# A change to a kernel

A Trainium2 kernel in Tile. Each change is traced through the code before it is run; then its result is given, and at the end why.

## The inputs

From the reference program:

~~~python
D_MODEL = 1024
BATCH = 1
SEQ = 256
DEPTH = 2
HEAD_DIM = 64
MOBA_HEADS = D_MODEL // (2 * HEAD_DIM)
NSA_HEADS = D_MODEL // (2 * HEAD_DIM)
NSA_KV_GROUPS = 2
NSA_HPG = NSA_HEADS // NSA_KV_GROUPS
MOBA_BLOCK = 256
MOBA_TOPK = 3
CMP_LEN = 32
CMP_STRIDE = 16
SLC_BLOCK = 64
SLC_TOPN = 16
WINDOW = 512
Q_CHUNK = 128
RMS_EPS = 1e-6
NEG = -1e9
FORCE_BONUS = 1e4
MOBA_W = MOBA_HEADS * HEAD_DIM
NSA_W = NSA_HEADS * HEAD_DIM
KV_W = NSA_KV_GROUPS * HEAD_DIM
SPLITS = [MOBA_W] * 4 + [NSA_W] + [KV_W] * 6 + [3 * NSA_HEADS] + [NSA_W]
D_IN = sum(SPLITS)
kernel_name = "hybrid_moba_nsa_sandwich_adaln"
_drawn_inputs = setup_inputs
def setup_inputs(seed: int = 0) -> dict:
    key = jax.random.key(seed)
    ks = jax.random.split(key, 16)
    L, D, dh = DEPTH, D_MODEL, HEAD_DIM
    nrm = lambda k, shape, s: jax.random.normal(k, shape, jnp.float32) * s
    return {
        "x": nrm(ks[0], (BATCH, SEQ, D), 1.0),
        "c": nrm(ks[1], (BATCH, D), 1.0),
        "w_ada": nrm(ks[2], (L, D, 3 * D), D ** -0.5),
        "b_ada": nrm(ks[3], (L, 3 * D), 0.01),
        "g_pre": 1.0 + nrm(ks[4], (L, D), 0.1),
        "g_post": 1.0 + nrm(ks[5], (L, D), 0.1),
        "w_in": nrm(ks[6], (L, D, D_IN), D ** -0.5),
        "w_out": nrm(ks[7], (L, D, D), D ** -0.5),
        "pe_k": nrm(ks[8], (L, CMP_LEN, dh), 0.1),
        "pe_v": nrm(ks[9], (L, CMP_LEN, dh), 0.1),
        "w_ck1": nrm(ks[10], (L, CMP_LEN * dh, dh), (CMP_LEN * dh) ** -0.5),
        "w_ck2": nrm(ks[11], (L, dh, dh), dh ** -0.5),
        "w_cv1": nrm(ks[12], (L, CMP_LEN * dh, dh), (CMP_LEN * dh) ** -0.5),
        "w_cv2": nrm(ks[13], (L, dh, dh), dh ** -0.5),
    }
def setup_inputs(seed=0):
    import zlib
    import numpy as np
    out = dict(_drawn_inputs(seed))
    spreads = {}
    factors = {'b_ada': 3.149, 'pe_k': 8.0}
    for name, (base, spread) in spreads.items():
        noise = np.random.default_rng([zlib.crc32(name.encode()), seed]).standard_normal(out[name].shape)
        drawn = base * np.exp(spread * noise) if base else spread * noise
        out[name] = __import__('jax').numpy.asarray(drawn.astype(out[name].dtype))
    for name, factor in factors.items():
        out[name] = (out[name] * factor).astype(out[name].dtype)
    return out
~~~

## The kernel

This version passes the check below.

~~~python
import numpy as np
import concourse.bacc as bacc
import concourse.bass as bass
import concourse.tile as tile
from concourse import mybir
from concourse.bass_utils import run_bass_kernel_spmd
from concourse.masks import make_identity
F32 = mybir.dt.float32
F32R = mybir.dt.float32r
BF16 = mybir.dt.bfloat16
AF = mybir.ActivationFunctionType
OP = mybir.AluOpType
AX = mybir.AxisListType
PSUM = bass.MemoryType.PSUM
P = 128
S = 256
D = 1024
NT = S // P
KK = D // P
HD = 64
NH = 8
NG = 2
NBLK = 4
T_PAD = 16
CMP_LEN = 32
CMP_STRIDE = 16
NEG = -1e9
EPS = 1e-6
SLOPES = [2.0 ** (-(h + 1)) for h in range(NH)]
O_QM, O_KM, O_VM, O_ZM = 0, 512, 1024, 1536
O_QN = 2048
O_KC, O_VC, O_KS, O_VS, O_KW, O_VW = 2560, 2688, 2816, 2944, 3072, 3200
O_GL = 3328
O_ZN = 3352
D_IN = 3864
UNIT = 1024
STAGES = [(0, 1), (1, 1), (2, 2), (4, 2), (6, 2)]
HIGH_ENGINE = (1, 2, 2, 1, 1)
ON_VECTOR = (0, 0, 2, 2)
ADA_AT = [((1, 1), 2, 3), ((0, 0, 2, 2), 2, 3), ((6, 6), 6, 6), ((2, 5), 5, 6)]
WARM = (1, 13, 6)
PLAN = """
0zn1 0cmp0 0cmp1 0vm0 0nsa0 0nsa3 0km0 0km1 0nsa2 0nsa1 0zm0 0wo0 0gate0 0qm0 0gate1 0gate2
0qm1 0moba1 0next0 0next1:p 0moba0:s 0zm1:d 0next2 0moba2 0moba3:v 0next3 0wo1 0next4 0out0
0post0 1h0 0out1 0post1 1V00:d 1h1 1V10 0na 1A0 1V01:d 1C:d 1V11 1A1 1K:d 1Q0 1Q1 1cmp0
1cmp1 1zn1 1nsa2 1zn0 1nsa0:s 1qm0 1nsa1:t 1qm1 1gate0 1km1:d 1km0 1zm0 1nsa3:v 1moba0:tv
1moba1:tv 1gate1 1zm1 1moba2 1moba3:s 1gate2 1wo0 1wo1 1out0 1post0 1out1 1post1
""".split()
NAMES = ["x", "c", "w_ada", "b_ada", "g_pre", "g_post", "w_in", "w_out",
         "pe_k", "pe_v", "w_ck1", "w_ck2", "w_cv1", "w_cv2"]
class Trunk:
    def __init__(self, tc, ins, out):
        self.tc = tc
        self.nc = tc.nc
        self.I = ins
        self.out = out
        self.depth = ins["w_ada"].shape[0]
        self.n = 0
        self.how = ""
        self.used = set()
        self.parts, self.pv, self.z = {}, {}, [None, None]
    def pool(self, name, bufs=1, **kw):
        return self.stack.enter_context(self.tc.tile_pool(name=name, bufs=bufs, **kw))
    def nm(self, base):
        self.n += 1
        return f"{base}_{self.n}"
    def tl(self, pool, shape, tag, dtype=F32, bufs=None):
        kw = {} if bufs is None else {"bufs": bufs}
        return pool.tile(shape, dtype, name=self.nm(tag), tag=tag, **kw)
    def constants(self):
        nc = self.nc
        cp = self.cp
        self.ident = cp.tile([P, P], F32, name="ident")
        make_identity(nc, self.ident)
        self.ones = cp.tile([P, 32], F32, name="ones")
        nc.vector.memset(self.ones, 1.0)
        self.half = cp.tile([P, 1], F32, name="half")
        nc.gpsimd.memset(self.half, -0.5)
        self.csz = cp.tile([P, KK, 32], F32, name="csz")
        nc.vector.memset(self.csz, 0.0)
    def tables(self):
        nc = self.nc
        cp = self.cp
        dist = self.tl(self.wp, [P, S], "S")
        nc.gpsimd.iota(dist, pattern=[[1, S]], base=-P, channel_multiplier=-1,
                       allow_small_or_imprecise_dtypes=True)
        self.bias = cp.tile([P, NH, S], BF16, name="bias")
        for h in range(NH):
            nc.vector.tensor_scalar_mul(self.bias[:, h, :], dist, SLOPES[h])
        nc.gpsimd.affine_select(
            out=self.bias[:, :, P:], in_=self.bias[:, :, P:],
            pattern=[[0, NH], [-1, P]], compare_op=OP.is_ge, fill=NEG,
            base=0, channel_multiplier=1)
        cd = self.tl(self.wp, [P, NT, T_PAD], "S")
        nc.gpsimd.iota(cd, pattern=[[-P, NT], [CMP_STRIDE, T_PAD]], base=CMP_LEN - 1,
                       channel_multiplier=-1, allow_small_or_imprecise_dtypes=True)
        self.cbias = cp.tile([P, NT, NH, T_PAD], F32, name="cbias")
        for h in range(NH):
            nc.vector.tensor_scalar_mul(self.cbias[:, :, h, :], cd, SLOPES[h])
        for qt in range(NT):
            nc.gpsimd.affine_select(
                out=self.cbias[:, qt], in_=self.cbias[:, qt],
                pattern=[[0, NH], [-CMP_STRIDE, T_PAD]], compare_op=OP.is_ge, fill=NEG,
                base=P * qt - (CMP_LEN - 1), channel_multiplier=1)
        self.valid = cp.tile([P, NT, NH], F32, name="valid")
        nc.vector.memset(self.valid, 1.0)
        nc.gpsimd.affine_select(
            out=self.valid, in_=self.valid, pattern=[[P, NT], [0, NH]],
            compare_op=OP.is_ge, fill=0.0, base=-(CMP_LEN - 1), channel_multiplier=1)
        self.hmask = cp.tile([P, NH], F32, name="hmask")
        nc.vector.memset(self.hmask, 1.0)
        nc.gpsimd.affine_select(
            out=self.hmask, in_=self.hmask, pattern=[[-T_PAD, NH]],
            compare_op=OP.is_ge, fill=0.0, base=0, channel_multiplier=1)
        nc.gpsimd.affine_select(
            out=self.hmask, in_=self.hmask, pattern=[[T_PAD, NH]],
            compare_op=OP.is_ge, fill=0.0, base=T_PAD - 1, channel_multiplier=-1)
        self.kbd = cp.tile([P, NG, 2 * T_PAD], F32, name="kbd")
        nc.vector.memset(self.kbd, 0.0)
    def load_x_c(self):
        nc = self.nc
        self.c8 = self.cp.tile([KK, P], F32, name="c8")
        nc.sync.dma_start(self.c8, self.I["c"][0].rearrange("(k p) -> k p", p=P))
        self.x = []
        for t in range(NT):
            xt = self.cp.tile([P, D], F32, name=f"x{t}")
            nc.sync.dma_start(xt, self.I["x"][0, t * P:(t + 1) * P, :])
            self.x.append(xt)
    def silu_c(self):
        nc = self.nc
        pc = self.tl(self.ps, [P, 512], "tr", bufs=2)
        nc.tensor.transpose(pc[:, :KK], self.c8, self.ident[:KK, :KK])
        th = self.cp.tile([P, KK], F32, name="cth")
        nc.scalar.activation(th, pc[:, :KK], AF.Tanh, scale=0.5)
        self.cs = self.cp.tile([P, KK], F32, name="cs")
        nc.vector.scalar_tensor_tensor(out=self.cs, in0=th, scalar=1.0, in1=pc[:, :KK],
                                       op0=OP.add, op1=OP.mult)
        nc.vector.tensor_scalar_mul(self.cs, self.cs, 0.5)
        nc.vector.tensor_copy(self.csz[:, :, 0], self.cs)
    def load_mod_rows(self, l):
        self.rows = self.tl(self.mp, [40, P], "modrows")
        for n, a, b in (("b_ada", 0, 24), ("g_pre", 24, 32), ("g_post", 32, 40)):
            self.nc.sync.dma_start(self.rows[a:b, :],
                                   self.I[n][l].rearrange("(k p) -> k p", p=P))
    def mod_rows(self, bank=("tr", 2)):
        nc = self.nc
        pt = self.tl(self.ps, [P, 512], bank[0], bufs=bank[1])
        nc.tensor.transpose(pt[:, :40], self.rows, self.ident[:40, :40])
        mc = self.tl(self.mp, [P, 40], "modb", bufs=2)
        nc.vector.tensor_copy(mc, pt[:, :40])
        nc.vector.tensor_scalar_add(mc[:, 8:16], mc[:, 8:16], 1.0)
        self.mb = mc
        self.mod = self.tl(self.mp, [P, 24], "mod", bufs=2)
    def ada_loads(self, l, spec, slots=None):
        wv = self.I["w_ada"][l].rearrange("(k p) c -> p k c", p=P)
        nk = UNIT // (spec[0][2] * P)
        units = []
        for u in range(KK // nk):
            for part, k0, n in spec:
                if slots:
                    raw = slots[len(units)].rearrange("p (k c) -> p k c", k=nk)
                else:
                    raw = self.tl(self.rp, [P, nk, n * P], "raw")
                c0 = part * D + k0 * P
                self.nc.sync.dma_start(raw, wv[:, u * nk:(u + 1) * nk, c0:c0 + n * P])
                units.append(raw)
        return units
    def ada_on_pe(self, pm, spec, i, raw, done=0):
        n = spec[0][2]
        nk = UNIT // (n * P)
        turns = 4 // (n * len(spec))
        first = done // len(spec) * nk
        u, part = divmod(i, len(spec))
        for j in range(nk):
            k = u * nk + j
            for c in range(n):
                r = part * n + c if turns == 1 else part + 2 * (k % 2)
                self.nc.tensor.matmul(pm[32 * r:32 * r + 32, :P], self.csz[:, k, :],
                                      raw[:, j, c * P:(c + 1) * P],
                                      start=first <= k < first + turns,
                                      stop=k >= KK - turns and not done)
    def ada_on_dve(self, spec, units):
        nc = self.nc
        w = spec[0][2] * P
        nk = UNIT // w
        acc = self.tl(self.wp, [P, 512], "acc", bufs=2)
        for i, raw in enumerate(units):
            out = acc[:, (i % len(spec)) * w:(i % len(spec) + 1) * w]
            for j in range(nk):
                k = (i // len(spec)) * nk + j
                if k == 0:
                    nc.vector.tensor_scalar_mul(out, raw[:, j], self.cs[:, k:k + 1])
                else:
                    nc.vector.scalar_tensor_tensor(
                        out=out, in0=raw[:, j], scalar=self.cs[:, k:k + 1], in1=out,
                        op0=OP.mult, op1=OP.add)
        return acc
    def ada_sum(self, pm, acc, start=True):
        for j in range(4):
            self.nc.tensor.matmul(pm[32 * j:32 * j + 32, :P], self.ones,
                                  acc[:, j * P:(j + 1) * P], start=start, stop=True)
    def ada_rows(self, pm):
        ev = self.tl(self.wp, [P, P], "accr", bufs=2)
        self.nc.scalar.copy(ev, pm[:, :P])
        return ev
    def ada_cols(self, spec, ev):
        nc = self.nc
        pc = self.tl(self.ps, [P, 512], "tr", bufs=2)
        nc.tensor.transpose(pc[:, :P], ev, self.ident)
        cols = pc[:, :P].rearrange("p (j r) -> p j r", r=32)[:, :, 0]
        part, k0, n = spec[0]
        parts = len(spec)
        box = (slice(None), slice(part, part + parts), slice(k0, k0 + n))
        m = self.mod.rearrange("p (a k) -> p a k", k=KK)[box]
        at = lambda c: cols[:, c:c + parts * n].rearrange("p (a k) -> p a k", k=n)
        nc.vector.tensor_add(m, at(0), self.mb[:, :24].rearrange("p (a k) -> p a k", k=KK)[box])
        if n * parts < 4:
            nc.vector.tensor_add(m, m, at(2))
        for part, k0, n in spec:
            if part:
                c = part * 8 + k0
                gc = 24 + 8 * (part - 1) + k0
                nc.vector.tensor_mul(self.mod[:, c:c + n], self.mod[:, c:c + n],
                                     self.mb[:, gc:gc + n])
    def ada(self, l, spec, on_pe):
        units = self.ada_loads(l, spec)
        pm = self.tl(self.ps, [P, 512], "tr", bufs=2)
        if on_pe:
            for i, raw in enumerate(units):
                self.ada_on_pe(pm, spec, i, raw)
        else:
            self.ada_sum(pm, self.ada_on_dve(spec, units))
        self.ada_cols(spec, self.ada_rows(pm))
    def warm(self, n):
        pw = self.tl(self.ps, [P, 512], "av", bufs=1)
        for _ in range(n):
            self.nc.tensor.matmul(pw[:, :P], self.ident, self.ident, start=True, stop=True)
    def gate_rows(self):
        nc = self.nc
        pt = self.tl(self.ps, [P, 512], "tr", bufs=2)
        nc.tensor.transpose(pt[:KK, :P], self.mod[:, 16:24], self.ident)
        row = self.tl(self.mp, [KK, P], "grow")
        nc.scalar.copy(row, pt[:KK, :P])
        dr = self.dp.tile([KK, P], F32, name=self.nm("gdram"), tag="gdram")
        nc.sync.dma_start(dr, row)
        G = self.tl(self.mp, [P, D], "modG")
        nc.sync.dma_start(G, dr.rearrange("k p -> (k p)").unsqueeze(0).broadcast_to([P, D]))
        return G
    def rstd(self, a, b):
        nc = self.nc
        r = self.tl(self.sp, [P, 1], "rstd")
        nc.vector.scalar_tensor_tensor(out=r, in0=a, scalar=EPS, in1=b,
                                       op0=OP.add, op1=OP.add)
        nc.gpsimd.tensor_tensor(r, r, self.half, op=OP.pow)
        return r
    def square(self, junk, src, ssq):
        self.nc.scalar.activation(junk, src, AF.Square, scale=D ** -0.5, accum_out=ssq)
    def xhat_square(self, t, pool, tag):
        h = self.tl(pool, [P, D], tag)
        ssq = self.tl(self.sp, [P, 2], "ssq")
        for half in range(2):
            cs = slice(half * 512, (half + 1) * 512)
            self.square(h[:, cs], self.x[t][:, cs], ssq[:, half:half + 1])
        return h, ssq
    def xhat_scale(self, t, h, r):
        for half in range(2):
            cs = slice(half * 512, (half + 1) * 512)
            self.nc.vector.tensor_scalar_mul(h[:, cs], self.x[t][:, cs], r)
        return h
    def hnorm(self, t):
        nc = self.nc
        xh, ssq = self.xhat_square(t, self.tp, "wide")
        self.xhat_scale(t, xh, self.rstd(ssq[:, 0:1], ssq[:, 1:2]))
        hT = self.tl(self.tp, [P, KK, P], "wide")
        ts = slice(t * P, (t + 1) * P)
        for q in range(2):
            pt = self.tl(self.ps, [P, 512], "tr", bufs=2)
            ks = slice(q * 4, q * 4 + 4)
            for j in range(4):
                k = q * 4 + j
                nc.tensor.transpose(pt[:, j * P:(j + 1) * P], xh[:, k * P:(k + 1) * P], self.ident)
            for j in range(4):
                k = q * 4 + j
                src = pt[:, j * P:(j + 1) * P]
                if j % 2:
                    nc.scalar.activation(hT[:, k], src, AF.Identity, bias=self.mod[:, k:k + 1],
                                         scale=self.mod[:, 8 + k:9 + k])
                else:
                    nc.vector.tensor_scalar(hT[:, k], src, self.mod[:, 8 + k:9 + k],
                                            self.mod[:, k:k + 1], op0=OP.mult, op1=OP.add)
            nc.scalar.copy(self.hH[:, ks, ts], hT[:, ks])
            nc.vector.tensor_sub(self.hL[:, ks, ts], hT[:, ks], self.hH[:, ks, ts].bitcast(F32))
    def load(self, pieces, nk, n):
        raw = self.tl(self.rp, [P, UNIT], "raw")
        rv = raw[:, :nk * n].rearrange("p (k c) -> p k c", k=nk)
        o = 0
        for src in pieces:
            w = src.shape[-1]
            self.nc.sync.dma_start(rv[:, :, o:o + w], src)
            o += w
        return raw, nk, n
    def split_hi(self, unit, tags=None, eng=None):
        raw, nk, n = unit
        hi = self.tl(self.mp if tags else self.hp, [P, UNIT], tags[0] if tags else "hi", F32R)
        if eng == 1 or eng is None and "d" not in self.how:
            self.nc.scalar.copy(hi[:, :nk * n], raw[:, :nk * n])
        else:
            self.nc.vector.tensor_copy(hi[:, :nk * n], raw[:, :nk * n])
        return hi
    def split_lo(self, unit, hi, tags=None):
        raw, nk, n = unit
        lo = self.tl(self.mp if tags else self.hp, [P, UNIT], tags[1] if tags else "lo", F32R)
        self.nc.vector.tensor_sub(lo[:, :nk * n], raw[:, :nk * n], hi[:, :nk * n].bitcast(F32))
        return (hi[:, :nk * n].rearrange("p (k c) -> p k c", k=nk),
                lo[:, :nk * n].rearrange("p (k c) -> p k c", k=nk))
    def split(self, unit, tags=None):
        return self.split_lo(unit, self.split_hi(unit, tags), tags)
    def load_split(self, pieces, nk, n, tags=None):
        return self.split(self.load(pieces, nk, n), tags)
    def weights(self, w, cols, tags=()):
        n = sum(b - a for a, b in cols)
        step = UNIT // n
        wv = w.rearrange("(k p) c -> p k c", p=P)
        parts = []
        for k0 in range(0, KK, step):
            nk = min(step, KK - k0)
            hv, lv = self.load_split([wv[:, k0:k0 + nk, a:b] for a, b in cols], nk, n,
                                     tags[k0 // step] if k0 // step < len(tags) else None)
            parts += [(hv[:, j], lv[:, j]) for j in range(nk)]
        return parts
    def mm3(self, out, aH, aL, bH, bL, first, last):
        nc = self.nc
        nc.tensor.matmul(out, aL, bH, start=first, stop=False)
        nc.tensor.matmul(out, aH, bL, start=False, stop=False)
        nc.tensor.matmul(out, aH, bH, start=False, stop=last)
    def tok_mm(self, t, parts, evac):
        n = parts[0][0].shape[-1]
        pj = self.tl(self.ps, [P, 512], "pj", bufs=3)
        ts = slice(t * P, (t + 1) * P)
        for k in range(KK):
            hv, lv = parts[k]
            self.mm3(pj[:, :n], self.hH[:, k, ts], self.hL[:, k, ts], hv, lv, k == 0, k == KK - 1)
        evac(t, pj[:, :n])
    def col_chunk(self, l, cols, evac, t=None):
        if t in (None, 0):
            self.chunk = (self.weights(self.I["w_in"][l], cols),
                          self.tl(self.ps, [P, 512], "pj", bufs=3))
        parts, pj = self.chunk
        lo, hi = (0, S) if t is None else (t * P, (t + 1) * P)
        for b in range(2):
            bs = slice(b * P, (b + 1) * P)
            for k in range(KK):
                hv, lv = parts[k]
                self.mm3(pj[:, b * S + lo:b * S + hi], hv[:, bs], lv[:, bs],
                         self.hH[:, k, lo:hi], self.hL[:, k, lo:hi], k == 0, k == KK - 1)
        if hi == S:
            evac(pj)
    def compress_in(self, l, pj):
        nc = self.nc
        pe = self.tl(self.mp, [2 * 16, P], "pe")
        for i, n in enumerate(("pe_k", "pe_v")):
            nc.sync.dma_start(pe[16 * i:16 * i + 16, :],
                              self.I[n][l].rearrange("(m r) d -> m (r d)", r=2))
        ppe = self.tl(self.ps, [P, 512], "tr", bufs=2)
        nc.tensor.transpose(ppe[:, :32], pe, self.ident[:32, :32])
        R = self.cmpR = self.tl(self.mp, [P, 2, 8, 34], "cmpR")
        for i in range(2):
            src = pj[:, i * S:(i + 1) * S].rearrange("p (a m r) -> p a m r", m=8, r=2)
            for g in range(NG):
                for r in range(2):
                    o = R[r * HD:(r + 1) * HD, i, :, g * 16:(g + 1) * 16].rearrange("p m a -> p a m")
                    s = src[g * HD:(g + 1) * HD, :, :, r]
                    if (g + r) % 2:
                        nc.scalar.copy(o, s)
                    else:
                        nc.vector.tensor_copy(o, s)
            nc.vector.tensor_copy(R[:, i, :, 32:34].rearrange("p m c -> p c m"),
                                  ppe[:, i * 16:i * 16 + 16].rearrange("p (c m) -> p c m", c=2))
    def compress_out(self, l):
        nc = self.nc
        sp = self.sp
        R = self.cmpR
        w1v = []
        for n in ("w_ck1", "w_cv1"):
            w1 = self.tl(self.rp, [P, 16, HD], "raw")
            nc.sync.dma_start(w1, self.I[n][l].rearrange("(m p) c -> p m c", p=P))
            w1v.append(w1)
        w2 = self.tl(self.mp, [P, P], "w2")
        nc.sync.dma_start(w2[0:HD, 0:HD], self.I["w_ck2"][l])
        nc.sync.dma_start(w2[0:HD, HD:P], self.I["w_ck2"][l])
        nc.sync.dma_start(w2[HD:P, 0:HD], self.I["w_cv2"][l])
        ph = self.tl(self.ps, [P, 512], "sc", bufs=2)
        for m in range(16):
            for i in range(2):
                nc.tensor.matmul(ph[i * HD:(i + 1) * HD, :33], w1v[i][:, m, :],
                                 R[:, i, m % 8, m // 8:m // 8 + 33],
                                 start=(m == 0), stop=(m == 15))
        hid = self.tl(sp, [P, 32], "hid", bufs=1)
        pb = self.tl(sp, [P, 1], "pbias", bufs=1)
        nc.vector.tensor_copy(pb, ph[:, 32:33])
        nc.vector.tensor_scalar_add(hid, ph[:, :32], pb)
        u = self.tl(sp, [P, 32], "gu", bufs=1)
        nc.vector.tensor_mul(u, hid, hid)
        nc.vector.tensor_scalar(u, u, 0.044715, 1.0, op0=OP.mult, op1=OP.add)
        nc.vector.tensor_mul(u, u, hid)
        nc.scalar.activation(u, u, AF.Tanh, scale=0.7978845608028654)
        nc.vector.tensor_scalar(u, u, 1.0, 0.5, op0=OP.add, op1=OP.mult)
        gel = self.tl(sp, [P, NG, 16], "gelu", bufs=1)
        nc.vector.tensor_mul(gel.rearrange("p g t -> p (g t)"), u, hid)
        grep = self.tl(sp, [P, NG, 4, 16], "gelr", bufs=1)
        for g in range(NG):
            nc.vector.tensor_copy(grep[HD:P, g], gel[HD:P, g:g + 1, :].broadcast_to([HD, 4, 16]))
        pk = self.tl(self.ps, [P, 512], "tr", bufs=2)
        nc.tensor.matmul(pk[:, :32], w2[0:HD, :], gel[0:HD].rearrange("p g t -> p (g t)"),
                         start=True, stop=True)
        nc.vector.tensor_copy(self.kbd[0:HD, :, 0:16],
                              pk[0:HD, :32].rearrange("p (g t) -> p g t", g=NG))
        nc.vector.tensor_copy(self.kbd[HD:P, :, 16:32],
                              pk[HD:P, :32].rearrange("p (g t) -> p g t", g=NG))
        pv = self.tl(self.ps, [P, 512], "tr", bufs=2)
        nc.tensor.matmul(pv[:, :HD], grep[HD:P].rearrange("p g j t -> p (g j t)"),
                         w2[HD:P, 0:HD], start=True, stop=True)
        self.vx = self.tl(self.mp, [P, NH, HD], "vx")
        nc.vector.tensor_tensor(
            self.vx, pv[:, :HD].unsqueeze(1).broadcast_to([P, NH, HD]),
            self.hmask.unsqueeze(2).broadcast_to([P, NH, HD]), op=OP.mult)
    def cmp_attn(self):
        nc = self.nc
        pt = self.tl(self.ps, [P, 512], "tr", bufs=2)
        for b in range(NBLK):
            nc.tensor.matmul(pt[b * 32:b * 32 + 32, :S], self.kbd[:, b // 2, :],
                             self.qn[:, b, :], start=True, stop=True)
        st = self.tl(self.wp, [P, 512], "S")
        nc.scalar.copy(st[:, :S], pt[:, :S])
        sc = self.tl(self.ps, [P, 512], "sc", bufs=2)
        for qt in range(NT):
            nc.tensor.transpose(sc[:, qt * P:(qt + 1) * P], st[:, qt * P:(qt + 1) * P], self.ident)
        n = NT * NH
        s = self.tl(self.wp, [P, n, T_PAD], "S")
        sv = s.rearrange("p n t -> p (n t)")
        nc.vector.tensor_add(sv, sc[:, :n * T_PAD], self.cbias.rearrange("p q h t -> p (q h t)"))
        mx = self.tl(self.sp, [P, n], "cmx", bufs=1)
        nc.vector.tensor_reduce(mx, s, axis=AX.X, op=OP.max)
        nc.vector.tensor_tensor(s, s, mx.unsqueeze(2).broadcast_to([P, n, T_PAD]), op=OP.subtract)
        nc.scalar.activation(sv, sv, AF.Exp)
        sm = self.tl(self.sp, [P, n], "csm", bufs=1)
        nc.vector.tensor_reduce(sm, s, axis=AX.X, op=OP.add)
        nc.vector.reciprocal(sm, sm)
        nc.vector.tensor_mul(sm, sm, self.valid.rearrange("p q h -> p (q h)"))
        nc.vector.tensor_mul(sm.rearrange("p (q h) -> p q h", q=NT),
                             sm.rearrange("p (q h) -> p q h", q=NT),
                             self.gate.rearrange("p q (h i) -> p q h i", i=3)[:, :, :, 0])
        nc.vector.tensor_mul(s, s, sm.unsqueeze(2).broadcast_to([P, n, T_PAD]))
        pt = self.tl(self.ps, [P, 512], "tr", bufs=2)
        for qt in range(NT):
            nc.tensor.transpose(pt[:, qt * P:(qt + 1) * P],
                                sv[:, qt * P:(qt + 1) * P], self.ident)
        self.pct = self.tl(self.mp, [P, S], "pct")
        nc.scalar.copy(self.pct, pt[:, :S])
    def softmax(self, sc, h, spans, w):
        nc = self.nc
        n = len(spans)
        s = self.tl(self.wp, [P, 512], "S")
        mn = self.tl(self.sp, [P, n], "mn")
        sm = self.tl(self.sp, [P, n], "sm")
        for i, (a, b) in enumerate(spans):
            nc.vector.tensor_tensor_reduce(
                out=s[:, a:b], in0=sc[:, a:b], in1=self.bias[:, h, S - (b - a):S],
                scale=-1.0, scalar=3.0e38, op0=OP.add, op1=OP.min, accum_out=mn[:, i:i + 1])
            nc.scalar.activation(s[:, a:b], s[:, a:b], AF.Exp, bias=mn[:, i:i + 1], scale=-1.0,
                                 accum_out=sm[:, i:i + 1])
        nc.vector.reciprocal(sm, sm)
        if w is not None:
            nc.vector.tensor_mul(sm, sm, w)
        for i, (a, b) in enumerate(spans):
            if b - a > P and "v" not in self.how or "s" in self.how:
                nc.scalar.activation(s[:, a:b], s[:, a:b], AF.Copy, scale=sm[:, i:i + 1])
            else:
                nc.vector.tensor_scalar_mul(s[:, a:b], s[:, a:b], sm[:, i:i + 1])
        return s
    def transposed(self, blocks, alt):
        nc = self.nc
        pt = self.tl(self.ps, [P, 512], "tr", bufs=2)
        for i, blk in enumerate(blocks):
            nc.tensor.transpose(pt[:, i * P:(i + 1) * P], blk, self.ident)
        ps = self.tl(self.pp, [P, 3 * P], "PT")
        if alt and "t" in self.how:
            nc.vector.tensor_copy(ps, pt[:, :3 * P])
        else:
            nc.scalar.copy(ps, pt[:, :3 * P])
        return ps
    def nsa_block(self, b):
        nc = self.nc
        g = b // 2
        av = self.tl(self.ps, [P, 512], "av", bufs=1)
        pts = []
        for j in range(2):
            h = 2 * b + j
            s01 = []
            for qt in range(NT):
                nk = (qt + 1) * P
                sc = self.tl(self.ps, [P, 512], "sc", bufs=2)
                o = sc[:, :2 * nk].rearrange("p (i k) -> p i k", i=2)
                q = self.qs[j][:, b, qt * P:(qt + 1) * P]
                nc.tensor.matmul(o, q, self.kL[:, g, :, :nk], start=True, stop=False)
                nc.tensor.matmul(o, q, self.kH[:, g, :, :nk], start=False, stop=True)
                s01.append(self.softmax(sc, h, [(0, nk), (nk, 2 * nk)],
                                        self.gate[:, qt, 3 * h + 1:3 * h + 3]))
            pts.append([self.transposed([s01[0][:, i * P:(i + 1) * P],
                                         s01[1][:, i * S:i * S + P],
                                         s01[1][:, i * S + P:(i + 1) * S]], i)
                        for i in range(2)])
        for j in range(2):
            h = 2 * b + j
            nc.tensor.matmul(av[j * HD:(j + 1) * HD, :S], self.vx[:, h, :], self.pct,
                             start=True, stop=False)
        for i in range(2):
            for j in range(2):
                o = av[j * HD:(j + 1) * HD, :]
                vc = slice(i * P + g * HD, i * P + (g + 1) * HD)
                nc.tensor.matmul(o[:, :S], self.vsw[:, 0, vc], pts[j][i][:, :S],
                                 start=False, stop=False)
                nc.tensor.matmul(o[:, P:S], self.vsw[:, 1, vc], pts[j][i][:, S:],
                                 start=False, stop=(i == 1))
        self.gate_out(av, 4 + b)
    def moba_block(self, b):
        nc = self.nc
        av = self.tl(self.ps, [P, 512], "av", bufs=1)
        pts = []
        for j in range(2):
            rows = slice(j * HD, (j + 1) * HD)
            sc = self.tl(self.ps, [P, 512], "sc", bufs=2)
            nc.tensor.matmul(sc[:, 0:P], self.qm[rows, b, 0:P], self.km[rows, b, 0:P],
                             start=True, stop=True)
            nc.tensor.matmul(sc[:, P:3 * P], self.qm[rows, b, P:S], self.km[rows, b, :],
                             start=True, stop=True)
            s = self.softmax(sc, 2 * b + j, [(0, P), (P, 3 * P)], None)
            pts.append(self.transposed([s[:, i * P:(i + 1) * P] for i in range(3)], j))
        for kt in range(2):
            for j in range(2):
                h = 2 * b + j
                o = av[j * HD:(j + 1) * HD, :]
                vc = slice(h * HD, (h + 1) * HD)
                if kt == 0:
                    nc.tensor.matmul(o[:, :S], self.vm[:, 0, vc], pts[j][:, :S],
                                     start=True, stop=False)
                else:
                    nc.tensor.matmul(o[:, P:S], self.vm[:, 1, vc], pts[j][:, S:],
                                     start=False, stop=True)
        self.gate_out(av, b)
    def gate_out(self, av, blk):
        nc = self.nc
        y = self.tl(self.mp, [P, S], "ytmp", bufs=1)
        nc.vector.scalar_tensor_tensor(out=y, in0=av[:, :S], scalar=0.5,
                                       in1=self.z[blk // 4][:, blk % 4, :],
                                       op0=OP.mult, op1=OP.mult)
        nc.scalar.copy(self.yH[:, blk, :], y)
        nc.vector.tensor_sub(self.yL[:, blk, :], y, self.yH[:, blk, :].bitcast(F32))
    def out_weights(self, l, i):
        w = self.I["w_out"][l].rearrange("(k p) c -> p k c", p=P)
        k0 = (4, 0)[i]
        for c in range(4):
            hv, lv = self.load_split([w[:, k0:k0 + 4, c * 256:c * 256 + 256]], 4, 256)
            for j in range(4):
                self.parts[c, k0 + j] = (hv[:, j], lv[:, j])
    def out_mm(self, t):
        ts = slice(t * P, (t + 1) * P)
        ks = ((4, 5, 6, 7), (0, 1, 2, 3))
        if t:
            cuts = [(0, 512), (512, 768), (768, D)]
            order = [(i, k4) for i in range(len(cuts)) for k4 in ks]
        else:
            cuts = [(0, 512), (512, D)]
            order = [(i, k4) for k4 in ks for i in range(len(cuts))]
        pos = [self.tl(self.ps, [P, 512], tag, bufs=n)
               for tag, n in (("pj", 3), ("pj", 3), ("sc", 2))[:len(cuts)]]
        for i, k4 in order:
            a, b = cuts[i]
            for c in range(a // 256, b // 256):
                for k in k4:
                    hv, lv = self.parts[c, k]
                    self.mm3(pos[i][:, c * 256 - a:c * 256 - a + 256], self.yH[:, k, ts],
                             self.yL[:, k, ts], hv, lv, k == 4 and c * 256 == a,
                             k == 3 and c * 256 + 256 == b)
        return [(slice(a, b), po[:, :b - a]) for (a, b), po in zip(cuts, pos)]
    def post(self, l, t, pos, G):
        nc = self.nc
        ts = slice(t * P, (t + 1) * P)
        y = self.tl(self.tp, [P, D], "wide")
        part = None
        for i, (cs, po) in enumerate(pos):
            ssq = self.tl(self.sp, [P, 1], f"ssq{i}")
            junk = self.tl(self.wp, [P, 512], "S")
            self.square(junk[:, :po.shape[-1]], po, ssq)
            if i == len(pos) - 1:
                r = self.rstd(part, ssq)
            elif i:
                nc.vector.tensor_add(part, part, ssq)
            else:
                part = ssq
            nc.vector.tensor_mul(y[:, cs], po, G[:, cs])
        for half in range(2):
            cs = slice(half * 512, (half + 1) * 512)
            nc.vector.scalar_tensor_tensor(out=self.x[t][:, cs], in0=y[:, cs], scalar=r,
                                           in1=self.x[t][:, cs], op0=OP.mult, op1=OP.add)
            if l == self.depth - 1:
                nc.sync.dma_start(self.out[0, ts, cs], self.x[t][:, cs])
    def ev_a(self, t, pj):
        nc = self.nc
        nc.scalar.copy(self.vsw[:, t], pj[:, :256])
        nc.scalar.activation(self.gate[:, t], pj[:, 256:280], AF.Tanh, scale=0.5)
        nc.vector.tensor_scalar(self.gate[:, t], self.gate[:, t], 1.0, 0.5,
                                op0=OP.add, op1=OP.mult)
    def ev_v(self, a, b):
        return lambda t, pj: self.nc.scalar.copy(self.vm[:, t, a:b], pj)
    def ev_k(self, pj):
        nc = self.nc
        self.kH = self.tl(self.tp, [P, NG, 2, S], "wide", F32R)
        self.kL = self.tl(self.tp, [P, NG, 2, S], "wide", F32R)
        v = pj.rearrange("p (i k) -> p i k", i=2)
        half = [slice(0, HD), slice(HD, P)]
        for g in range(NG):
            for r in (g, 1 - g):
                if r == g:
                    nc.scalar.copy(self.kH[half[r], g], v[half[g]])
                else:
                    nc.vector.tensor_copy(self.kH[half[r], g], v[half[g]])
        for g in range(NG):
            for r in range(2):
                nc.vector.tensor_sub(self.kL[half[r], g], v[half[g]],
                                     self.kH[half[g], g].bitcast(F32))
    def ev_qn(self, i):
        nc = self.nc
        def f(pj):
            v = pj.rearrange("p (b q) -> p b q", b=2)
            bs = slice(2 * i, 2 * i + 2)
            half = [slice(0, HD), slice(HD, P)]
            for j in range(2):
                nc.scalar.activation(self.qs[j][half[j], bs], v[half[j]], AF.Copy, scale=0.125)
            for j in range(2):
                nc.vector.scalar_tensor_tensor(
                    out=self.qs[j][half[1 - j], bs], in0=v[half[j]], scalar=0.125,
                    in1=self.qs[j][half[j], bs].bitcast(F32), op0=OP.mult, op1=OP.subtract)
            nc.scalar.activation(self.qn[:, bs], v, AF.Copy, scale=0.125)
        return f
    def ev_q(self, dst, i, scale=0.125):
        return lambda pj: self.nc.scalar.activation(
            dst[:, 2 * i:2 * i + 2].rearrange("p b q -> p (b q)"), pj, AF.Copy, scale=scale)
    def ev_z(self, side, i):
        nc = self.nc
        def f(pj):
            o = self.z[side][:, 2 * i:2 * i + 2].rearrange("p b q -> p (b q)")
            nc.scalar.activation(o, pj, AF.Tanh, scale=0.5)
            nc.vector.scalar_tensor_tensor(out=o, in0=o, scalar=1.0, in1=pj,
                                           op0=OP.add, op1=OP.mult)
        return f
    def start_layer(self):
        self.hH = self.tl(self.mp, [P, KK, S], "hH", F32R)
        self.hL = self.tl(self.mp, [P, KK, S], "hL", F32R)
        self.vsw = self.tl(self.mp, [P, NT, 256], "vsw")
        self.gate = self.tl(self.mp, [P, NT, 24], "gate")
    def alloc_q(self):
        self.qn = self.tl(self.mp, [P, NBLK, S], "modG")
        self.qs = [self.tl(self.mp, [P, NBLK, S], f"qs{j}", F32R) for j in range(2)]
    COLS_A = [(O_VS, O_VS + 128), (O_VW, O_GL + 24)]
    VM0 = 232
    COLS_A0 = COLS_A + [(O_VM, O_VM + VM0)]
    COLS_C = [(O_KC, O_KC + 256)]
    COLS_K = [(O_KS, O_KS + 128), (O_KW, O_KW + 128)]
    def first_layer_start(self):
        nc = self.nc
        l = 0
        wv = self.I["w_in"][l].rearrange("(k p) c -> p k c", p=P)
        tags = [("qm", 1), ("km", 1), ("qs0", 1), ("qs1", 1), ("yH", 2), ("yL", 2)]
        tags += tags
        spec = [[(0, k, n), (1, k, n)] for k, n in STAGES]
        def loads(s):
            k, n = STAGES[s]
            slots = []
            while len(slots) < 2 * n:
                tag, m = tags.pop(0)
                t = self.tl(self.mp, [P, m, UNIT], tag)
                slots += [t[:, i] for i in range(m)]
            ada = self.ada_loads(l, spec[s], slots)
            ks = slice(k, k + n)
            cols = [self.COLS_A0, [(O_KC, O_KS + 128), (O_KW, O_KW + 128)],
                    [(O_QN, O_QN + 512)], [(O_ZN, O_ZN + 256)]]
            return ada, [self.load([wv[:, ks, a:b] for a, b in c], n, sum(b - a for a, b in c))
                         for c in cols]
        self.load_mod_rows(0)
        ua, uw = loads(0)
        self.warm(WARM[0])
        self.silu_c()
        self.warm(WARM[1])
        xT = [self.tl(self.tp, [P, 4, S], "wide") for _ in range(2)]
        sq = [self.xhat_square(t, self.mp, ("z", "modG")[t]) for t in range(NT)]
        xh = [self.xhat_scale(t, h, self.rstd(ssq[:, 0:1], ssq[:, 1:2]))
              for t, (h, ssq) in enumerate(sq)]
        self.start_layer()
        pm = self.tl(self.ps, [P, 512], "av", bufs=1)
        def xt(t, q):
            pt = self.tl(self.ps, [P, 512], "tr", bufs=2)
            for j in range(4):
                k = q * 4 + j
                nc.tensor.transpose(pt[:, j * P:(j + 1) * P], xh[t][:, k * P:(k + 1) * P],
                                    self.ident)
            o = xT[q][:, :, t * P:(t + 1) * P]
            pv = pt.rearrange("p (j c) -> p j c", j=4)
            if q:
                nc.scalar.copy(o, pv)
            else:
                nc.vector.tensor_copy(o, pv)
        xt(0, 0)
        self.ada_on_pe(pm, spec[0], 0, ua[0])
        xt(1, 0)
        self.mod_rows(("pj", 3))
        for i in range(1, len(ua)):
            self.ada_on_pe(pm, spec[0], i, ua[i])
        self.ada_cols(spec[0], self.ada_rows(pm))
        self.warm(WARM[2])
        pA = [self.tl(self.ps, [P, 512], "pj", bufs=3) for _ in range(2)]
        pC = self.tl(self.ps, [P, 512], "pj", bufs=3)
        pK = self.tl(self.ps, [P, 512], "sc", bufs=2)
        pQ = [self.tl(self.ps, [P, 512], "sc", bufs=2), self.tl(self.ps, [P, 512], "av", bufs=1)]
        def project_tok(ks, w):
            for n, (h, v) in enumerate(((self.hH, w[0]), (self.hL, w[0]), (self.hH, w[1]))):
                for t in range(NT):
                    for j, k in enumerate(ks):
                        nc.tensor.matmul(pA[t], h[:, k, t * P:(t + 1) * P], v[:, j],
                                         start=(k == 0 and n == 0), stop=(k == KK - 1 and n == 2))
        def project_cols(ks, w, b):
            dst = banks[b // 2]
            w = w[1 + b // 4]
            bs = slice(b % 4 * P, (b % 4 + 1) * P)
            for j, k in enumerate(ks):
                self.mm3(dst[:, (b % 2) * S:(b % 2 + 1) * S], w[0][:, j, bs],
                         w[1][:, j, bs], self.hH[:, k], self.hL[:, k],
                         k == 0 and b % 2 == 0, k == KK - 1 and b % 2 == 1)
        for s, (k0, n) in enumerate(STAGES):
            ks = range(k0, k0 + n)
            kc = slice(k0, k0 + n)
            hT = self.tl(self.wp, [P, n, S], "S")
            for j, k in enumerate(ks):
                nc.vector.tensor_scalar(hT[:, j], xT[k // 4][:, k % 4], self.mod[:, 8 + k:9 + k],
                                        self.mod[:, k:k + 1], op0=OP.mult, op1=OP.add)
            hi = self.split_hi(uw[0], None, HIGH_ENGINE[s])
            nc.scalar.copy(self.hH[:, kc], hT)
            nc.vector.tensor_sub(self.hL[:, kc], hT, self.hH[:, kc].bitcast(F32))
            w = [self.split_lo(uw[0], hi)] + [self.split(u) for u in uw[1:]]
            if s + 1 < len(STAGES):
                ua, uw = loads(s + 1)
                on_dve = ON_VECTOR[s]
                if on_dve:
                    acc = self.ada_on_dve(spec[s + 1], ua[:on_dve])
            project_tok(ks, w[0])
            if s == 0:
                xt(0, 1)
                xt(1, 1)
                banks = [pC, pK] + pQ + [self.tl(self.ps, [P, 512], "tr", bufs=2)]
            for b in range(10):
                if s + 1 < len(STAGES):
                    if b == 0:
                        pm = self.tl(self.ps, [P, 512], "tr", bufs=2)
                    for i in range(on_dve, len(ua)):
                        if ADA_AT[s][0][i - on_dve] == b:
                            self.ada_on_pe(pm, spec[s + 1], i, ua[i], on_dve)
                    if ADA_AT[s][1] == b:
                        if on_dve:
                            self.ada_sum(pm, acc, False)
                        ev = self.ada_rows(pm)
                    if ADA_AT[s][2] == b:
                        self.ada_cols(spec[s + 1], ev)
                project_cols(ks, w, b)
        return pA, pC, pK, pQ, banks[4]
    def first_layer_rest(self, pA, pC, pK, pQ, pZ):
        nc = self.nc
        self.tables()
        for t in range(NT):
            self.ev_a(t, pA[t][:, :280])
            nc.scalar.copy(self.vm[:, t, :self.VM0], pA[t][:, 280:])
        self.ev_k(pK)
        self.compress_in(0, pC)
        self.alloc_q()
        for i in range(2):
            self.ev_qn(i)(pQ[i])
        self.first("zn", 0)
        self.z[1] = self.tl(self.mp, [P, 4, S], "z")
        self.ev_z(1, 0)(pZ)
    def chunk_qm(self, l, i):
        self.col_chunk(l, [(O_QM + 256 * i, O_QM + 256 * i + 256)], self.ev_q(self.qm, i))
    def chunk_km(self, l, i):
        self.col_chunk(l, [(O_KM + 256 * i, O_KM + 256 * i + 256)], self.ev_q(self.km, i, 1.0))
    def chunk_z(self, l, side, i):
        o = (O_ZM, O_ZN)[side] + 256 * i
        self.col_chunk(l, [(o, o + 256)], self.ev_z(side, i))
    def vm_parts(self, l, a, b):
        return self.weights(self.I["w_in"][l], [(O_VM + a, O_VM + b)])
    def first(self, name, l):
        fresh = (name, l) not in self.used
        self.used.add((name, l))
        return fresh
    def step(self, token):
        l, (name, _, how) = int(token[0]), token[1:].partition(":")
        kind, i = name.rstrip("0123456789"), name.lstrip("abcdefghijklmnopqrstuvwxyzACKQV")
        i = int(i or 0)
        self.how = how
        if kind == "zn":
            if self.first("zn", l):
                self.z[1] = self.tl(self.mp, [P, 4, S], "z")
            self.chunk_z(l, 1, i)
        elif kind == "zm":
            if self.first("zm", l):
                self.z[0] = self.tl(self.mp, [P, 4, S], "z")
            self.chunk_z(l, 0, i)
        elif kind == "vm":
            p = self.vm_parts(l, self.VM0, 512)
            for t in range(NT):
                self.tok_mm(t, p, self.ev_v(self.VM0, 512))
        elif kind in ("qm", "km"):
            if self.first("qm", l):
                self.qm = self.tl(self.mp, [P, NBLK, S], "qm")
                self.km = self.tl(self.mp, [P, NBLK, S], "km")
            (self.chunk_qm if kind == "qm" else self.chunk_km)(l, i)
        elif kind == "cmp":
            (self.cmp_attn if i else lambda: self.compress_out(l))()
        elif kind in ("nsa", "moba"):
            if self.first("y", l):
                self.yH = self.tl(self.mp, [P, KK, S], "yH", F32R)
                self.yL = self.tl(self.mp, [P, KK, S], "yL", F32R)
            (self.nsa_block if kind == "nsa" else self.moba_block)(i)
        elif kind == "gate":
            if i < 2:
                self.ada(l, [(2, 4 * i, 4)], "p" in how)
            else:
                self.G = self.gate_rows()
        elif kind == "next":
            if i == 0:
                self.load_mod_rows(l + 1)
                self.mod_rows()
            else:
                self.ada(l + 1, [((i - 1) // 2, 4 * ((i - 1) % 2), 4)], "p" in how)
        elif kind == "wo":
            self.out_weights(l, i)
        elif kind == "na":
            self.next_a = self.weights(self.I["w_in"][l + 1], self.COLS_A,
                                       (("qm", "km"), ("qs0", "qs1")))
        elif kind == "out":
            self.pos = self.out_mm(i)
        elif kind == "post":
            self.post(l, i, self.pos, self.G)
        elif kind == "h":
            if i == 0:
                self.start_layer()
            self.hnorm(i)
        elif kind == "A":
            self.tok_mm(i, self.next_a, self.ev_a)
        elif kind == "V":
            i, t = divmod(i, 10)
            if self.first("vm", l):
                self.vm = self.tl(self.mp, [P, NT, 512], "vm")
            if t == 0:
                self.pv[i] = self.vm_parts(l, 256 * i, 256 * i + 256)
            self.tok_mm(t, self.pv[i], self.ev_v(256 * i, 256 * i + 256))
        elif kind == "C":
            self.col_chunk(l, self.COLS_C, lambda pj: self.compress_in(l, pj),
                           i if name[1:] else None)
        elif kind == "K":
            self.col_chunk(l, self.COLS_K, self.ev_k)
        elif kind == "Q":
            if self.first("qs", l):
                self.alloc_q()
            self.col_chunk(l, [(O_QN + 256 * i, O_QN + 256 * i + 256)], self.ev_qn(i))
    def run(self):
        from contextlib import ExitStack
        with ExitStack() as self.stack:
            self.cp = self.pool("const")
            self.rp = self.pool("raw", bufs=8)
            self.hp = self.pool("split", bufs=8)
            self.mp = self.pool("main", bufs=1)
            self.tp = self.pool("wide", bufs=2)
            self.wp = self.pool("work", bufs=3)
            self.pp = self.pool("probT", bufs=3)
            self.sp = self.pool("small", bufs=4)
            self.dp = self.pool("dram", bufs=2, space=bass.MemoryType.DRAM)
            self.ps = self.pool("psum", bufs=1, space=PSUM)
            self.constants()
            self.load_x_c()
            self.vm = self.tl(self.mp, [P, NT, 512], "vm")
            with self.tc.manual_schedule():
                started = self.first_layer_start()
            self.first_layer_rest(*started)
            for token in PLAN:
                self.step(token)
def kernel(**inputs):
    nc = bacc.Bacc("TRN2", target_bir_lowering=False, num_devices=1)
    arrays, aps = {}, {}
    for name in NAMES:
        a = np.ascontiguousarray(inputs[name])
        key = f"in_{name}_dram"
        arrays[key] = a
        aps[name] = nc.dram_tensor(key, a.shape, mybir.dt.from_np(a.dtype),
                                   kind="ExternalInput").ap()
    out = nc.dram_tensor("out_0_dram", tuple(inputs["x"].shape), F32,
                         kind="ExternalOutput").ap()
    with tile.TileContext(nc) as tc:
        Trunk(tc, aps, out).run()
    r = run_bass_kernel_spmd(nc, [arrays], core_ids=[0])
    return r.results[0]["out_0_dram"]
~~~

## The check

Each version is built for the chip and then run in the instruction-level simulator with its race detector on. The run must end, and the outputs must be finite and agree with the reference within bounds. A version can fail by a data race, a semaphore race, a deadlock, NaN or inf, wrong values, a read of memory that it has not written, or a refusal by the build. The simulator fills memory that was never written with NaN and refuses most reads of bytes that still belong to an earlier tile. Tile gives a tile its slot at its first write; tiles of one tag take their slots in the order in which the code first writes them, while other ready work may be reordered; a deadlock over slots is found when the kernel is built. The race detector takes semaphore waits and drains, with what follows from them, as order. Queue order serves between TensorE's matmuls and transposes, except in the row-tile case below; on another engine it does not order a compute instruction's write after an earlier compute instruction's read, whatever the distance. It also counts as data races, when nothing orders them, two engines on one PSUM bank and 32-partition quadrant, reads included; two matmuls from different row tiles of one tiling mode into one bank and quadrant; and two Pool instructions in which different Q7 cores both read or both write the same 16 partitions, the cores being counted from each operand's start partition. A wait on an engine's compute instruction covers its earlier compute instructions. Most reads of SBUF or PSUM bytes last written under another tensor's name are refused, padding included.

## Change 1, to the kernel above

~~~diff
--- before.py
+++ after.py
@@ -510,18 +510,19 @@
                                          s01[1][:, i * S:i * S + P],
                                          s01[1][:, i * S + P:(i + 1) * S]], i)
                         for i in range(2)])
-        for j in range(2):
-            h = 2 * b + j
-            nc.tensor.matmul(av[j * HD:(j + 1) * HD, :S], self.vx[:, h, :], self.pct,
-                             start=True, stop=False)
-        for i in range(2):
+        with self.tc.tile_critical():
             for j in range(2):
-                o = av[j * HD:(j + 1) * HD, :]
-                vc = slice(i * P + g * HD, i * P + (g + 1) * HD)
-                nc.tensor.matmul(o[:, :S], self.vsw[:, 0, vc], pts[j][i][:, :S],
-                                 start=False, stop=False)
-                nc.tensor.matmul(o[:, P:S], self.vsw[:, 1, vc], pts[j][i][:, S:],
-                                 start=False, stop=(i == 1))
+                h = 2 * b + j
+                nc.tensor.matmul(av[j * HD:(j + 1) * HD, :S], self.vx[:, h, :], self.pct,
+                                 start=True, stop=False)
+            for i in range(2):
+                for kt in range(2):
+                    for j in range(2):
+                        o = av[j * HD:(j + 1) * HD, :]
+                        vc = slice(i * P + g * HD, i * P + (g + 1) * HD)
+                        nc.tensor.matmul(o[:, kt * P:S], self.vsw[:, kt, vc],
+                                         pts[j][i][:, kt * S:S + kt * P],
+                                         start=False, stop=(i == 1 and kt == 1))
         self.gate_out(av, 4 + b)
     def moba_block(self, b):
         nc = self.nc
@@ -536,17 +537,18 @@
                              start=True, stop=True)
             s = self.softmax(sc, 2 * b + j, [(0, P), (P, 3 * P)], None)
             pts.append(self.transposed([s[:, i * P:(i + 1) * P] for i in range(3)], j))
-        for kt in range(2):
-            for j in range(2):
-                h = 2 * b + j
-                o = av[j * HD:(j + 1) * HD, :]
-                vc = slice(h * HD, (h + 1) * HD)
-                if kt == 0:
-                    nc.tensor.matmul(o[:, :S], self.vm[:, 0, vc], pts[j][:, :S],
-                                     start=True, stop=False)
-                else:
-                    nc.tensor.matmul(o[:, P:S], self.vm[:, 1, vc], pts[j][:, S:],
-                                     start=False, stop=True)
+        with self.tc.tile_critical():
+            for kt in range(2):
+                for j in range(2):
+                    h = 2 * b + j
+                    o = av[j * HD:(j + 1) * HD, :]
+                    vc = slice(h * HD, (h + 1) * HD)
+                    if kt == 0:
+                        nc.tensor.matmul(o[:, :S], self.vm[:, 0, vc], pts[j][:, :S],
+                                         start=True, stop=False)
+                    else:
+                        nc.tensor.matmul(o[:, P:S], self.vm[:, 1, vc], pts[j][:, S:],
+                                         start=False, stop=True)
         self.gate_out(av, b)
     def gate_out(self, av, blk):
         nc = self.nc
~~~

### Trace

1. The diff, in order.
 - Hunk 1a, `nsa_block`: opens `with self.tc.tile_critical():` around every AV matmul. The two `self.vx`/`self.pct` matmuls move inside, writing `av` (PSUM tag "av", bufs=1), partitions 0-63 and 64-127, columns 0-255.
 - Hunk 1b, `nsa_block`: the loop nest becomes i, kt, j. The index forms become `o[:, kt * P:S]`, `self.vsw[:, kt, vc]`, `pts[j][i][:, kt * S:S + kt * P]` and `stop=(i == 1 and kt == 1)`.
 - Hunk 2, `moba_block`: the four AV matmuls are unchanged in content and move inside a second `tile_critical`.
 - No tile shape, tag, pool size or explicit semaphore is changed.

2. Do the new slices in hunk 1b address the same bytes?
 - kt=0: `o[:, 0:256]` is 256 columns. The moving operand is `pts[j][i][:, 0:256]`, also 256, with `vsw[:, 0, vc]`. The old form was `o[:, :S]` with `[:, :S]`, which is identical.
 - kt=1: `o[:, 128:256]` is 128 columns. The moving operand is `pts[j][i][:, 256:384]`, also 128. The old form was `[:, S:]` of a `[P, 3 * P]` tile, so 256 to 384, again identical.
 - `vc` for i=1, g=1 is 192:256, inside the 256 columns of `vsw`. The shapes match on all eight trips.

3. Is the accumulation kept? For each j the sequence on its 64 partitions is vx with `start=True`, then (i=0,kt=0), (0,1), (1,0), (1,1). Before it was the same per j. The trips of j=0 and j=1 are now interleaved per kt. Their outputs lie in quadrants 0-1 and 2-3, and the Trainium skill's PSUM page makes the cleared region the bank times the quadrants written. So the j=1 `start` does not clear the bits of j=0. The last matmul of each j carries `stop=True`. The sums are the same.

4. Are there races between matmuls in the section? Every one contracts over 128 partitions (`self.vx[:, h, :]`, `self.vsw[:, kt, vc]`, `self.vm[:, 0, vc]`), so none uses a partial row tile. The two outputs are column tiles of one bank. TensorE queue order covers matmuls of this kind, so no semaphore is needed between them.

5. What does the section require before it can be placed? `tile_critical` makes its operations atomic for scheduling. The outside instructions it depends on must be placed before it, and nothing outside can be interleaved with its matmuls. The producers of everything it reads are `self.vx`, `self.pct`, `self.vsw`, and all four entries `pts[0][0]`, `pts[0][1]`, `pts[1][0]`, `pts[1][1]`.

6. Can all four `pts` tiles be live at once? They come from `transposed`: `ps = self.tl(self.pp, [P, 3 * P], "PT")`. The pool is `self.pp = self.pool("probT", bufs=3)`, and `tl` passes no override here because `bufs` is None. So tag "PT" has three slots, and `nsa_block` makes four tiles: j=0 gives i=0 and i=1, then j=1 gives i=0 and i=1.

7. The slots by hand for token `0nsa0`, the first block to use "PT". (`0cmp0`, `0cmp1` and `0vm0` do not call `transposed`.)
 - `pts[0][0]` is first written by `nc.scalar.copy(ps, ...)`: slot 0.
 - `pts[0][1]`: slot 1.
 - `pts[1][0]`: slot 2.
 - `pts[1][1]` needs a slot, and the first that can come free is that of one of the three above.

8. Who releases a slot? A tile is released after all its accessors. The readers of `pts[0][0]` are the matmuls (i=0, kt=0, j=0) and (i=0, kt=1, j=0). The readers of `pts[0][1]` are the i=1, j=0 pair, and those of `pts[1][0]` are the i=0, j=1 pair. All six sit inside the new section.

9. How did the old version get through with three slots? Its AV matmuls were separate schedulable instructions. The vx matmuls and the i=0, j=0 pair need only `vx`, `pct`, `vsw` and `pts[0][0]`. They could be placed while the copy into `pts[1][1]` still lacked a slot. After them `pts[0][0]` was released, the fourth copy took slot 0, and the i=1, j=1 pair followed. The order with i outermost suits exactly this, since the last tile written is among the last read.

10. Does the new version have any such way out? The copy into `pts[1][1]` waits for a release of `pts[0][0]`, `pts[0][1]` or `pts[1][0]`. Each release waits for a matmul in the section. The section cannot start until `pts[1][1]` has been written, since the matmuls (i=1, kt=0, j=1) and (i=1, kt=1, j=1) read it. That is a closed cycle. Reordering other ready work does not help, because no other instruction reads these three tiles. `with self.tc.manual_schedule()` covers only `first_layer_start`, so it plays no part here.

11. Could the scheduler split the section and place its i=0 part first? That would contradict its being atomic. Interleaving a ScalarE copy between its matmuls is precisely what atomicity excludes.

12. The remaining place is `moba_block`. It makes two "PT" tiles, `pts[0]` and `pts[1]`, one per j. Two fit in three slots, and earlier blocks' tiles are freed by their own sections. `av` has bufs=1; its previous holder is read last by `gate_out` of the preceding block, which lies outside this section and before it. The `moba` section closes no cycle.

13. The `av` slot in `nsa_block` needs the same look. Its first write is now inside the section. The earlier holders of "av" are the warm-up tiles, `pm` and `pQ[1]`. The last of them, `pQ[1]`, is read by `self.ev_qn(i)(pQ[i])` in `first_layer_rest`, ahead of `0nsa0` and outside the section. That release does not depend on the section, so it adds no second cycle.

14. Weighing. The slot cycle of steps 7 to 10 occurs at the first `nsa` block on every schedule: four live "PT" tiles against three slots. The forecast is that building the kernel finds a deadlock over the "PT" slots at `0nsa0`, before any simulation.

Verdict before the run: it deadlocks (chance of passing: 4 in 100).

### Result

The version deadlocked.

~~~text
DeadlockException: Deadlock detected!
Tile PT_202_1229 (needed by I-1230, InstTensorCopy from kernel.py::490) is waiting for a slot of tag 'PT' of pool 'probT' (bufs=3); all of that tag's slots are held by PT_188_1183, PT_190_1189, PT_200_1223.
Tile tr_215_1282 (needed by I-1283, InstMatmult from kernel.py::485) is waiting for a slot of tag 'tr' of pool 'psum' (bufs=2); all of that tag's slots are held by tr_201_1225, tr_213_1276.
Tile sc_251_1485 (needed by I-1486, InstMatmult from kernel.py::505) is waiting for a slot of tag 'sc' of pool 'psum' (bufs=2); all of that tag's slots are held by sc_221_1302, sc_247_1471.
Tile S_222_1305 (needed by I-1308, InstCustomDveAnt from kernel.py::467) is waiting for a slot of tag 'S' of pool 'work' (bufs=3); all of that tag's slots are held by S_206_1251, S_210_1265, S_218_1291.
Tile z_298_1664 (needed by I-1726, InstActivation from kernel.py::655) is waiting for a slot of tag 'z' of pool 'main' (bufs=1); all of that tag's slots are held by z_137_921.
Tile acc_403_2166 (needed by I-2167, InstTensorScalarPtr from kernel.py::192) is waiting for a slot of tag 'acc' of pool 'work' (bufs=2); all of that tag's slots are held by acc_323_1761, acc_338_1851.
Tile raw_434_2282 (needed by I-2283, InstDMACopy from kernel.py::165) is waiting for a slot of tag 'raw' of pool 'raw' (bufs=8); all of that tag's slots are held by raw_370_1999, raw_371_2001, raw_372_2003, raw_373_2005, raw_398_2157, raw_399_2159, raw_400_2161, raw_401_2163.
If the tiles on a line above must be live at the same time, raise bufs= for their tag or give some of them another tag.
  line 907, in kernel: with tile.TileContext(nc) as tc:
~~~

## Trying a fix

Steps 6 to 10 found it: `PT_202_1229` is `pts[1][1]`, and the holders `PT_188_1183`, `PT_190_1189`, `PT_200_1223` are the other three. A section boundary between `i=0` and `i=1` frees two slots; `bufs=4` would add 1536 bytes per partition to nearly full SBUF.

~~~diff
--- before.py
+++ after.py
@@ -511,10 +511,10 @@
                                          s01[1][:, i * S + P:(i + 1) * S]], i)
                         for i in range(2)])
-        with self.tc.tile_critical():
-            for j in range(2):
-                h = 2 * b + j
-                nc.tensor.matmul(av[j * HD:(j + 1) * HD, :S], self.vx[:, h, :], self.pct,
-                                 start=True, stop=False)
-            for i in range(2):
+        for i in range(2):
+            with self.tc.tile_critical():
+                for j in range(2 if i == 0 else 0):
+                    h = 2 * b + j
+                    nc.tensor.matmul(av[j * HD:(j + 1) * HD, :S], self.vx[:, h, :], self.pct,
+                                     start=True, stop=False)
                 for kt in range(2):
                     for j in range(2):
~~~

The first section reads only `pts[0][0]` and `pts[1][0]`, both already in slots, so it can run before `pts[1][1]` is written and then frees two slots. The second section follows that copy. Matmul order, `start` and `stop` stay, and no tile grows. The next block finds slots in code order. The remaining risk is a fault of the critical sections themselves, such as a missing wait or the first write of `av` inside one, which the deadlock hid. Chance of passing: 80 in 100.

The patched version passed the check.

The run confirms that two sections per `nsa_block` fit three "PT" slots, so the patch cures the deadlock; the patched version was not run on a chip. It gives up one thing: the `i=0` and `i=1` matmuls are no longer one atomic unit, so other work may come between them. `moba_block` reads two "PT" tiles per section and needs no mending. The alternative `bufs=4` was counted.

## Why change 1 failed

The deciding rule comes from the meaning of `tile_critical`, whose operations are atomic for scheduling, and from slot release, which waits for all accessors of a tile: every tile that is written outside a section and read inside it must have been written, and so hold a slot, before the section starts. Before the change the AV matmuls were separate instructions, so the `i=0` ones could release a "PT" tile while the last copy still waited.

On a chip. The build stops while the instructions are being ordered, so no program exists and nothing reaches a chip.

The trace in hindsight. The forecast was right, and by the real cause: steps 6 to 10 decided it. The printed holders and the waiting tile match the order of step 7.

The result settles the doubt of step 11: the builder did not split the section to place its `i=0` part early. With the boundary written into the code, the patched version passed. That pass supports steps 3 and 4, on accumulation and row tiles, and steps 12 and 13, on "PT" in `moba_block` and the single "av" slot. Step 5 rests on the meaning of an atomic section, which the message bears out.

To carry over. When separate instructions are gathered into a `tile_critical` section, count the tiles of each tag that are written outside and read inside it. They must all be live together, so that tag's `bufs` must be at least that count, even if the unfenced code got by with fewer. Count also each tile of the tag that is first written before the last of these and last used after the section: `pts[0][1]` holds the third slot while the patch's first section reads only two "PT" tiles. Where the slots do not suffice, divide the section so that its first part releases what the next part's producers need.
